# A change to a kernel

A Trainium2 kernel in raw Bass. Each change is traced through the code before it is run; then its result is given, and at the end why.

## The inputs

From the reference program:

~~~python
D_MODEL = 1024
BATCH = 1
SEQ = 256
DEPTH = 1
N_MEM = 256
HEAD_DIM = 64
FOX_HEADS = D_MODEL // HEAD_DIM
FOX_W = FOX_HEADS * HEAD_DIM
SB_HEADS = D_MODEL // HEAD_DIM
SB_W = SB_HEADS * HEAD_DIM
LRU_W = D_MODEL
LRU_BLOCKS = D_MODEL // HEAD_DIM
LRU_BW = LRU_W // LRU_BLOCKS
LRU_CONV = 4
LRU_C = 8.0
MEM_HEADS = 4
MEM_HD = D_MODEL // MEM_HEADS
MEM_W = MEM_HEADS * MEM_HD
N_BRANCH = 4
BRANCH_W = D_MODEL
D_FF = ((8 * D_MODEL // 3 + 255) // 256) * 256
FFN_CONV = 3
Q_BLOCK = 128
EPS = 1e-6
N_IN = 3 * FOX_W + FOX_HEADS + 2 * LRU_W + 3 * SB_W + MEM_W + N_BRANCH * D_MODEL
DEPTH_2 = 2
GRID_W = 64
CTX_LEN = 256
BRANCH_W_2 = 512
NA_HEADS = 8
NA_DH = BRANCH_W_2 // NA_HEADS
NA_WIN_R = 8
NA_WIN_C = 16
DA_HEADS = 4
DA_DH = 64
DA_VD = 2 * DA_DH
DA_QK = DA_HEADS * 2 * DA_DH
GM_GROUPS = 4
GM_CHUNK = 128
GM_GW = BRANCH_W_2 // GM_GROUPS
N_BRANCH_2 = 3
N_EXPERTS = 16
EC_CAPACITY = 2
EXPERT_FF = 1024
ROPE_THETA = 10000.0
ROPE_AXIS = DA_DH // 2
N_MOD = 6
def setup_inputs(seed=0):
    out = dict(first_inputs(seed))
    for name, value in second_inputs(seed + 1).items():
        if name != "x":
            out[name + "_2"] = value
    return out
def setup_inputs(seed=0):
    import zlib
    import numpy as np
    out = dict(_drawn_inputs(seed))
    spreads = {}
    factors = {'attn_norm_g': 5.416,
     'mem_norm_g': 8.0,
     'fox_q_norm_g': 8.0,
     'fox_k_norm_g': 8.0,
     'lru_conv_b': 4.619,
     'lru_b_a': 21.411,
     'lru_b_x': 8.0,
     'mem_q_norm_g': 8.0,
     'mem_k_norm_g': 8.0,
     'b_gate': 8.0,
     'ffn_norm_g': 4.198,
     'ffn_conv_b': 8.0,
     'g_norm1_2': 3.32,
     'g_norm2_2': 4.277,
     'na_rpb_2': 25.742,
     'da_lam_q1_2': 7.172,
     'da_lam_k1_2': 8.0,
     'da_lam_q2_2': 5.335,
     'da_lam_k2_2': 43.196,
     'da_subln_g_2': 25.078,
     'gm_ln_g_2': 5.86,
     'gm_ln_b_2': 8.0,
     'gm_b_s_2': 3.535}
    for name, (base, spread) in spreads.items():
        noise = np.random.default_rng([zlib.crc32(name.encode()), seed]).standard_normal(out[name].shape)
        drawn = base * np.exp(spread * noise) if base else spread * noise
        out[name] = jnp.asarray(drawn.astype(out[name].dtype))
    for name, factor in factors.items():
        out[name] = (out[name] * factor).astype(out[name].dtype)
    return out
~~~

## The kernel

This version passes the check below. Parts that the changes do not touch are left out, as marked.

~~~python
from contextlib import ExitStack, contextmanager
import numpy as np
import concourse.bass as bass
from concourse import mybir
F32 = mybir.dt.float32
F32R = mybir.dt.float32r
ACT = mybir.ActivationFunctionType
ALU = mybir.AluOpType
AX = mybir.AxisListType
P = 128
D = 1024
DC = D // P
T = 256
# ... lines 14 to 19 left out
BW = 512
BC = BW // P
# ... lines 22 to 29 left out
R = 4
PIECE = 1024
WORDS = 2 * PIECE
AHEAD = 3
NB = 8
# ... lines 35 to 63 left out
TILE = DC * 512
# ... lines 65 to 67 left out
STREAM_WORDS = (6 + 4 + 6 + 6 + 16 + 2 + FC // 2) * TILE + FC * D \
    + LAYERS * ((12 + 8) * TILE + 3 * 2 * (TILE + BC * 512) + (2 + 6 * EXPERTS) * TILE) \
# ... lines 70 to 75 left out
EXPERTS_AT = []
PIECES = STREAM_WORDS // PIECE
BLOCK_PIECES = ((6 + 4 + 6 + 6 + 16 + 2 + FC // 2) * TILE + FC * D) // PIECE
MERGE_PIECES = 3 * 2 * (TILE + BC * 512) // PIECE + 2 * TILE // PIECE
MIX_PIECES = (8 * TILE + 3 * 2 * (TILE + BC * 512) + 2 * TILE) // PIECE
# ... lines 81 to 87 left out
def _mark():
    at = 22 * 4
    def steps(part, slots, split):
        nonlocal at
        for slot in slots:
            at += split
            if ada_step(part, slot):
                RAW[at:at + 2] = ADA
                at += 2
                if ada_step(part, slot)[2] == DC - 1:
                    ADA_LAST[ada_step(part, slot)[:2]] = at - 1
    steps(0, range(32), 2)
    at += BLOCK_PIECES - 22 * 4 - 64
    for layer in range(LAYERS):
# ... lines 102 to 110 stand in the diff
    assert at == PIECES
def expert_at(layer, e, i):
    return EXPERT_PIECES * e + i - 2 * sum(x < (e, i) for x in AHEAD_OF[layer])
_mark()
SPLIT_AT = [p for p in range(PIECES) if RAW[p] == SPLIT]
SPLIT_NO = np.concatenate([[0], np.cumsum(RAW == SPLIT)])
GPS_LOW = np.zeros(PIECES + 64, bool)
def _mark_low():
    split = np.array(SPLIT_AT)
    block = 226
    layer = MIX_PIECES
    for lo, hi in ((24, 40), (88, 152), *((block + l * layer + 12, block + l * layer + 32) for l in range(LAYERS)),
                   (block + 32, block + 35)):
        GPS_LOW[split[lo:hi]] = True
_mark_low()
class Cursor:
    def __init__(self, who):
# ... lines 128 to 132 left out
        self.ring = list(range(NB))
        self.turn = 0
        self.uses = [0] * NB
# ... lines 136 to 140 left out
    def base(self, kind):
        return self.rounds.get(kind, 0)
# ... lines 143 to 157 left out
    def set_ring(self, banks):
        while len(self.places) < self.g:
            self.place(len(self.places))
        assert len(self.places) == self.g, (self.who, len(self.places), self.g)
        self.ring, self.turn = list(banks), 0
# ... lines 163 to 176 left out
def build(nc, a, out):
    ctx = ExitStack()
    with ctx:
        sb = lambda name, shape: ctx.enter_context(nc.sbuf_tensor(name, shape, F32))
        sem = lambda name: ctx.enter_context(nc.semaphore(name))
        with ExitStack() as place:
            ring = place.enter_context(nc.sbuf_tensor("ring", [P, R, WORDS], F32))
# ... lines 184 to 186 left out
        ring_lo = ctx.enter_context(nc.sbuf_tensor("ring_lo", [P, R, WORDS], F32R))
# ... lines 188 to 226 left out
        landed = [sem(f"landed{s}") for s in range(R)]
# ... lines 228 to 230 left out
        bank_full = [sem(f"bank_full{b}") for b in range(NB)]
        bank_free = [sem(f"bank_free{b}") for b in range(NB)]
# ... lines 233 to 313 left out
        placed = sem("placed")
# ... lines 315 to 328 left out
        def loop(eng, cur, n, pieces=0, banks=0, steps=None, steps_per=0):
            assert pieces % (2 * R) == 0 and banks % NB == 0
            p0, g0, ahead = cur.p, cur.g, cur.s - cur.p
            with eng.Fori(0, n) as i:
                cur.i, cur.pieces_per, cur.banks_per = i, pieces, banks // NB
# ... lines 334 to 354 left out
        def split_hi(act, cur):
            no, slot, at = int(SPLIT_NO[cur.s]), cur.s // 2 % R, cur.s % 2 * PIECE
            act.wait_ge(landed[slot], cur.piece_use(cur.s, 1, 16, 2 * R))
# ... lines 358 to 363 left out
        def split_lo(eng, cur):
            no, slot, at = int(SPLIT_NO[cur.s]), cur.s // 2 % R, cur.s % 2 * PIECE
# ... lines 366 to 378 left out
        def split_ahead(eng, cur):
            while True:
                while RAW[cur.s] and cur.s < PIECES:
                    cur.s += 1
                if cur.s >= PIECES or SPLIT_NO[cur.s] >= SPLIT_NO[cur.p] + AHEAD or cur.s > cur.p + 2 * R - 2:
# ... lines 384 to 393 left out
        def next_piece(eng, cur, n=1):
# ... lines 395 to 402 left out
        def raw_piece(pe, cur):
            slot, at = cur.p // 2 % R, cur.p % 2 * PIECE
            assert RAW[cur.p]
            pe.wait_ge(landed[slot], 16 * (cur.p // (2 * R) + 1))
# ... lines 407 to 423 left out
        def piece_of(pe, cur):
            assert RAW[cur.p] == SPLIT
            j, slot, at = int(SPLIT_NO[cur.p]) % 4, cur.p // 2 % R, cur.p % 2 * PIECE
# ... lines 427 to 433 left out
        def bank_parts(pe, cur, parts, turn=False):
# ... lines 435 to 446 left out
        def read_bank(eng, cur, mine, op, piece=False):
# ... lines 448 to 456 left out
        def skip_fm(eng, cur, banks, kc=DC):
            for j in range(banks):
                read_bank(eng, cur, False, None, piece=(kc == DC or j % 2 == 1))
        def fm_banks(pe, cur, moving, n, banks, kc=DC, ready=None):
            for c in range(banks):
# ... lines 462 to 464 left out
                for k in range(kc):
                    block = c * kc + k
# ... lines 467 to 471 left out
                    last = three(ps[:, b, 0:n], (hi[:, at], lo[:, at]), moving(k), k == 0, k == kc - 1)
                    if block % 8 == 7 and k < kc - 1:
# ... lines 474 to 498 left out
        def copies(eng, who, cur, dst, banks, n, scale=1.0, func=None, tm=False, first=0):
# ... lines 500 to 547 left out
        def att_pe(pe, cur, at, also=lambda slot: None):
            nk, n, per = at["nk"], at["n"], at["per"]
            kc = nk // P
# ... lines 551 to 565 left out
            def turn(r, j):
# ... lines 567 to 572 left out
                for a in chunks[j]:
                    for k in range(kc):
# ... lines 575 to 580 left out
            def product(r):
# ... lines 582 to 585 left out
                for at_ in range(0, len(parts), width):
                    for j in range(kc):
                        for rows, col, pairs in parts[at_:at_ + width]:
                            last = nc.tensor.matmul(ps[rows, at["y_bank"] + col // 512, col % 512:col % 512 + T], *pairs[j],
                                                    start=(j == 0), stop=(j == kc - 1))
# ... lines 591 to 615 left out
        def att_act(act, cur, steps, at, also=lambda slot: None):
            nk, n, per = at["nk"], at["n"], at["per"]
            kc = nk // P
# ... lines 619 to 667 left out
        def att_dve(dve, cur, steps, at, also=lambda slot: None):
# ... lines 669 to 717 left out
        def pair_att(n, nk, q, q0, k, k0, v, v0, y, y0, per, bias=None, diff=False):
            kc = nk // P
# ... lines 720 to 722 left out
            def pv(r):
                if diff:
                    return [(slice(0, P), 0, [(v[:, v0 + k_, r * P:(r + 1) * P], pt_all[:, 0, k_, :])
                                                 for k_ in range(kc)])]
                return [(slice(64 * a, 64 * a + 64), 0,
                         [(v[:, v0 + k_, r * P + 64 * a:r * P + 64 * a + 64], pt_all[:, a, k_, :])
                          for k_ in range(kc)]) for a in range(2)]
# ... lines 730 to 735 left out
        Y2 = wk(10496, 3, BC, 2 * T)
        NAB = wk(16640, 4, 2, 2, T)
        K2, V2, Q2 = wk(6400, BC, 2 * T), wk(8448, 4, BW), Y2[:, 0]
        K3, V3, Q3 = Y2[:, 2], wk(16640, 4, BW), Y2[:, 1]
# ... lines 740 to 747 left out
        def turn_in_read(eng, who, cur, tiles, col0, behind=None):
# ... lines 749 to 814 left out
        def main_norm_act(act, cur, steps, n, shift=None, split=True, streams=None):
# ... lines 816 to 840 left out
        def main_norm_dve(dve, cur, steps, n, gain, shift=None, split=True, streams=None, between=lambda: None):
# ... lines 842 to 873 left out
        def norm_ready(pe, cur, n, streams=None):
# ... lines 875 to 894 left out
        def head_norm(parts, chunks, width):
            at, placed = 0, []
            for j, (x, n, gain, post) in enumerate(parts):
                placed.append((x[:, :, 0:n], wk(2048 * j, chunks, n), slice(at, at + n // P), gain, post))
                at += n // P
            return dict(parts=placed, tiles=at, chunks=chunks, width=width, cols=2 * max(chunks * P // width, 1) if width >= P else HEADS)
# ... lines 901 to 905 left out
        def head_norm_pe(pe, cur, h, ahead=lambda: None, between=lambda: None):
# ... lines 907 to 928 left out
        def head_norm_act(act, cur, steps, h, after_squares=lambda: None, ahead=lambda: None, between=lambda: None):
# ... lines 930 to 940 left out
        def qk_written(eng, cur, behind=0):
            for g in (cur.g - behind - 2, cur.g - behind - 1):
                eng.wait_ge(bank_free[cur.bank(g)], cur.bank_use(1, g))
        def head_norm_dve(dve, cur, steps, h, ahead=lambda: None, between=lambda: None):
# ... lines 945 to 978 left out
        def v_pe(pe, cur, kv=0):
# ... lines 980 to 1321 left out
                if i == 15:
                    dve.wait_ge(lru_root, 1)
                    steps(nc.vector.tensor_tensor(LI, LI, LR, ALU.mult))
                if 16 <= i < 20:
                    for c in (2 * i - 32, 2 * i - 31):
                        ins = nc.vector.tensor_tensor_scan(LXC[:, c, :], LA[:, c, :], LI[:, c, :], 0.0, ALU.mult, ALU.add)
                    steps(ins)
                if i == 20:
                    steps(nc.vector.tensor_tensor(LY, LXC, LG, ALU.mult))
                sb_piece_read(dve, "dve", cur, i)
                if i < DC:
                    skip_banks(cur, 1)
# ... lines 1334 to 1342 stand in the diff
                if ada is not None:
                    ada_pe(pe, cur, ada, slot)
                slot += 1
            for i in range(branches):
                for h in range(2):
                    for _ in range(2):
                        two_pieces(in_a()(n), DC)
                    if h == 0:
                        pe.wait_ge(y_lo, cur.base("y") + 1 + i)
                    for _ in range(kc // 4):
                        two_pieces(lambda k: (yh[:, k, :], yl[:, k, :]), kc)
            if ada is not None:
                ada_pe(pe, cur, ada, slot)
            cur.add("y", branches)
# ... lines 1357 to 1364 left out
        def merge_act(act, cur, branches, kc, n, y, bias):
            yh, _ = y_split(kc, n)
            for i in range(branches):
                for h in range(2):
                    act.wait_ge(gate_used, cur.base("merge") + 1 + h + i * 2)
                    if h == 0:
                        nc.scalar.activation(yh, y[:, i, :, 0:n], ACT.Copy).then_inc(y_hi, 1)
                    for j in range(4):
                        def op(bank, j=j):
                            b = {} if bias is None else {"bias": bias(i, 4 * h + j)}
                            return nc.scalar.activation(GATE[:, j, 0:n], bank[:, 0:n], ACT.Sigmoid, **b)
                        read_bank(act, cur, True, op, piece=True)
                    last = (i, h) == (branches - 1, 1)
                    if last:
                        for c in range(4):
                            mix_hi_act(c, n)
                    for j in range(4):
                        read_bank(act, cur, False, None, piece=(kc == DC or j % 2 == 1))
                        if last and j > 0:
# ... lines 1384 to 1392 stand in the diff
                    ada_dve(dve, cur, ada, slot)
                slot += 1
            steps(nc.vector.memset(MIXT[:, :, 0:n], 0.0))
            dve.drain().then_inc(gate_used, 1)
            cur.add("merge", 1)
            for i in range(branches):
                dve.wait_ge(y_hi, cur.base("y") + 1 + i)
                nc.vector.tensor_tensor(yl, y[:, i, :, 0:n], f32(yh), ALU.subtract).then_inc(y_lo, 1)
                for h in range(2):
                    for _ in range(2):
                        skip_fm(dve, cur, 2)
                        behind_two()
                    dve.wait_ge(bank_free[cur.bank(cur.g - 1)], cur.bank_use(1, cur.g - 1))
                    for j in range(4):
                        def op(bank, j=j):
                            steps(nc.vector.tensor_tensor(GATE[:, j, 0:n], GATE[:, j, 0:n], bank[:, 0:n], ALU.mult))
                            m = MIXT[:, 4 * h + j, 0:n]
                            return nc.vector.tensor_tensor(m, m, GATE[:, j, 0:n], ALU.add)
                        read_bank(dve, cur, True, op, piece=(kc == DC or j % 2 == 1))
                        if (j + 1) * kc % (2 * DC) == 0:
                            behind_two()
                    dve.drain().then_inc(gate_used, 1)
            if ada is not None:
                ada_dve(dve, cur, ada, slot)
            cur.add("merge", 2 * branches)
            cur.add("y", branches)
# ... lines 1419 to 1430 left out
        def out_dve(dve, cur, n, gain=None):
# ... lines 1432 to 1450 left out
        def up_loop(eng, cur, tile_, steps=None, per=0):
# ... lines 1452 to 1506 left out
        def down_read(eng, cur, read, behind=None):
# ... lines 1508 to 1527 left out
        def ada_pe(pe, cur, merge, slot):
            if slot > 0 and ada_step(merge, slot - 1) and ada_step(merge, slot - 1)[2] == DC - 1:
                n = ADA_NO[ada_step(merge, slot - 1)[:2]]
                pe.wait_ge(ada_taken, n + 1)
                pick = ident.rearrange("p (q r) -> p q r", q=4)[:, :, 0:2]
                for c in range(4):
                    last = nc.tensor.matmul(ps[:, 6 + n % 2, 8 * c:8 * c + 8], ROWS[:, c * P:(c + 1) * P], pick, start=True, stop=True)
                last.then_inc(ada_turned, 1)
            if not ada_step(merge, slot):
                return
            layer, g, k = ada_step(merge, slot)
            n = ADA_NO[layer, g]
            if k == 0:
                pe.wait_ge(cs_ready, 1)
                if n >= 2:
                    pe.wait_ge(ada_added, n - 1)
            for q in range(4):
                if q % 2 == 0:
                    piece = raw_piece(pe, cur)
                last = nc.tensor.matmul(ps[32 * q:32 * q + 32, 6 + n % 2, :], CS[:, k, :], piece[:, q % 2 * 512:q % 2 * 512 + 512],
                                        start=(k == 0), stop=(k == DC - 1))
                if (k, q) == (DC - 1, 3):
                    assert cur.p - 1 == ADA_LAST[layer, g]
                    last.then_inc(ada_full, 1)
                elif q % 2 == 1:
                    raw_used(last, cur)
        def ada_dve(dve, cur, merge, slot):
            if slot > 0 and ada_step(merge, slot - 1) and ada_step(merge, slot - 1)[2] == DC - 1:
                layer, g, _ = ada_step(merge, slot - 1)
                n, lo = ADA_NO[layer, g], layer * MODC + 16 * g
                dve.wait_ge(ada_turned, n + 1)
                b = ada_par[:, lo:lo + 16].rearrange("p (q c) -> p c q", q=4).unsqueeze(3).to_broadcast([P, 4, 4, 2])
                mod = MOD[:, lo:lo + 16, :].rearrange("p (q c) s -> p c q s", q=4)
                nc.vector.tensor_tensor(mod, ps[:, 6 + n % 2, 0:32].rearrange("p (c q s) -> p c q s", c=4, q=4), b, ALU.add)\
                    .then_inc(ada_added, 1)
            if ada_step(merge, slot) and ada_step(merge, slot)[2] == DC - 1:
                n = ADA_NO[ada_step(merge, slot)[:2]]
                dve.wait_ge(ada_full, n + 1)
                dve.sem_inc(piece_used[ADA_LAST[ada_step(merge, slot)[:2]] % 4], 1)
                if n > 0:
                    dve.wait_ge(ada_turned, n)
                nc.vector.tensor_copy(ROWS[:, :], ps[:, 6 + n % 2, :]).then_inc(ada_taken, 1)
# ... lines 1570 to 1573 left out
        def proj2_pe(pe, cur, nq, ready):
            first_banks(pe, cur, in_a()(2 * T), 2 * T, ready)
            fm_banks(pe, cur, in_a()(2 * T), 2 * T, BC - 3)
            fm_banks(pe, cur, in_a()(nq), nq, BC)
# ... lines 1578 to 1586 left out
        na_x = [pair_att(4, 2 * T, Q2, 0, K2, 0, V2, 0, Y2[:, 0], 0, per, bias=na_bias) for per in NA_PER]
        na_ctx = pair_att(4, T, Q2, T, K2, T, V2, 2, Y2[:, 0], T, 2)
        da_x = [pair_att(4, 2 * T, Q3, 0, K3, 0, V3, 0, Y2[:, 1], 0, per, diff=True) for per in DA_PER]
        da_ctx = pair_att(4, T, Q3, T, K3, T, V3, 2, Y2[:, 1], T, 1, diff=True)
# ... lines 1591 to 1620 left out
        def qk3(i, nq):
            return (Q3, nq, HD ** -0.5) if i < BC else (K3, 2 * T, 1.0)
        def rope_pe(pe, cur, i, piece_g):
            x, _, _ = qk3(i, T)
            pe.wait_ge(bank_free[cur.bank(piece_g)], cur.bank_use(1, piece_g))
            bank_parts(pe, cur, [(P, 0, T, [(cst("swap"), x[:, i % BC, 0:T])])])
        def rope_dve(dve, cur, steps, i):
            x = qk3(i, T)[0][:, i % BC, 0:T]
# ... lines 1629 to 1633 left out
        def proj3_pe(pe, cur, slot, nq):
            if 1 <= slot <= 2 * BC:
                rope_pe(pe, cur, slot - 1, cur.g - 1)
            if slot == 2 * BC:
                lam_pe(pe, cur)
            if slot < 2 * BC:
                n = qk3(slot, nq)[1]
                fm_banks(pe, cur, in_a()(n), n, 1)
        def proj3_act(act, cur, slot, nq):
            if 1 <= slot <= 2 * BC:
                skip_banks(cur, 1)
            if slot == 2 * BC:
                lam_act(act, cur)
            if slot < 2 * BC:
                x, n, scale = qk3(slot, nq)
                copies(act, "act", cur, lambda j: x[:, j, 0:n], 1, n, scale, first=slot % BC)
        def proj3_dve(dve, cur, steps, slot, nq, lam_init):
            if 1 <= slot <= 2 * BC:
                rope_dve(dve, cur, steps, slot - 1)
            if slot == 2 * BC:
                skip_banks(cur, 1)
                lam_dve(dve, cur, steps, lam_init, cur.g - 1)
            if slot < 2 * BC:
                x, n, scale = qk3(slot, nq)
                copies(dve, "dve", cur, lambda j: x[:, j, 0:n], 1, n, scale, first=slot % BC)
        def value_of(slot, nq):
            if nq == T:
                return slot - 2 * BC if slot >= 2 * BC and slot < 2 * BC + 4 else None
# ... lines 1662 to 1688 left out
        def da_norm(n, lam_init):
            return head_norm([(Y2[:, 1], n, lambda c: p2("subln"), 1.0 - lam_init)], BC, P)
# ... lines 1691 to 1694 left out
        def gmlp_pe(pe, cur, tt, layer, lam_init):
            if layer == 0:
                for slot in range(4):
                    ada_pe(pe, cur, 1, slot)
            def behind_sums():
                if layer == 0:
                    for slot in range(4, DC):
                        ada_pe(pe, cur, 1, slot)
# ... lines 1703 to 1707 left out
            for m in range(tt):
                g = cur.g - tt
                pe.wait_ge(bank_free[cur.bank(g)], cur.bank_use(1, g))
                bank_parts(pe, cur, [(P, c * P, P, [(GU[:, m, c * P:(c + 1) * P], ident)]) for c in range(BC)], turn=True)
# ... lines 1712 to 1723 left out
        def gmlp_dve(dve, cur, steps, tt, layer, lam_init):
# ... lines 1725 to 1730 left out
            def layer_norm():
# ... lines 1732 to 1739 left out
                if layer == 0:
                    ada_dve(dve, cur, 1, DC - 1)
# ... lines 1742 to 1755 left out
        def gmlp_mix_act(act, cur, tt):
            skip_banks(cur, tt)
            for m in range(tt):
                read_bank(act, cur, True, lambda bank, m=m: nc.scalar.activation(
                    Y2[:, 2, :, m * P:(m + 1) * P], bank.rearrange("p (c t) -> p c t", c=BC), ACT.Copy))
        XIN = wk(0, DC, EXPERTS, 2, CAP)
        YE = wk(8192, 2, 4, D)
        H2 = [YE[:, m // 2, m % 2, :] for m in range(4)]
        GT = wk(16384, 2, 4, T)
        PH = wk(18432, 4, EXPERTS * CAP)
        AFF = small[:, 0:64].rearrange("p (m e) -> p m e", m=4)
        H2_HI, H2_LO = (A[:, j].rearrange("p k t -> p (k t)").rearrange("p (m d) -> p m d", m=4) for j in range(2))
        ONE = WKR[:, 18432:18432 + 4 * EXPERTS * CAP].rearrange("p (m e) -> p m e", m=4)
        HID, SG = wk(18432, 2, 512), wk(18432 + 1024, 512)
        HIDT = wk(18432 + 1536, 4, P)
        AUX = wk(4224, 8)
        AFFW = wk(4352, 2, 64)
# ... lines 1773 to 1794 stand in the diff
            def token_rows(i):
                m, h = i // 2, i % 2
                bank_parts(pe, cur, [(P, c * P, P, [(HF[:, 4 * h + c, m * P:(m + 1) * P], ident)])
# ... lines 1798 to 1834 stand in the diff
            act.wait_ge(aff_logits, cur.base("route") + 1)
            skip_banks(cur, 1)
            nc.scalar.activation(AFF[:, 0:tt, :], AFF[:, 0:tt, :], ACT.Exp).then_inc(aff_exp, 1)
            for i in range(2 * tt):
                if i == ROWS_FIRST:
                    skip_banks(cur, 1)
                m, h = i // 2, i % 2
                read_bank(act, cur, True, lambda bank, m=m, h=h: nc.scalar.activation(
                    H2[m][:, h * 512:(h + 1) * 512], bank, ACT.Copy))
                if h == 1:
                    act.wait_ge(bank_free[cur.bank(cur.g - 1)], cur.bank_use(1, cur.g - 1))
                    nc.scalar.activation(H2_HI[:, m, :], H2[m], ACT.Copy).then_inc(h2_hi, 1)
            skip_banks(cur, 1)
            for s in range(st):
                for c in range(DC):
                    read_bank(act, cur, c % 2 == 0, lambda bank, s=s, c=c: nc.scalar.activation(
                        XIN[:, c, :, s, :], bank.rearrange("p (e i) -> p e i", e=EXPERTS), ACT.Copy))
            for s in range(st):
                for half in range(2):
                    read_bank(act, cur, True, lambda bank, s=s, half=half: nc.scalar.activation(
                        GT[:, s, 2 * half:2 * half + 2, :], bank.rearrange("p (g t) -> p g t", g=2), ACT.Copy))
            cur.add("route", 1)
# ... lines 1857 to 1869 stand in the diff
            steps(dve.drain())
            nc.vector.memset(AFFW[:, :, :], 0.0)
            nc.vector.memset(UNIT[0:64, :], 1.0)
            steps(nc.vector.memset(PLACE[0:64, :], 0.0))
            wide = lambda x: x.unsqueeze(2).to_broadcast([P, tt, 16])
            g = cur.g
            dve.wait_ge(bank_full[cur.bank(g)], cur.bank_use(1, g))
            lg = ps[:, cur.bank(g), 0:16 * tt].rearrange("p (m e) -> p m e", m=tt)
            steps(nc.vector.tensor_reduce(aux, lg, AX.X, ALU.max))
            read_bank(dve, cur, True, lambda bank: nc.vector.tensor_tensor(aff, lg, wide(aux), ALU.subtract))
            dve.drain().then_inc(aff_logits, 1)
            dve.wait_ge(aff_exp, cur.base("route") + 1)
# ... lines 1882 to 1891 left out
            row = ps[0:rows, b, 0:T]
            for j in range(CAP // 8):
                steps(nc.vector.max(TOP[0:rows, j, :], row))
                ins = nc.vector.match_replace(LEFT[0:rows, :], TOP[0:rows, j, :], row, -1.0)
                if j == 0:
                    ins.then_inc(bank_free[b], 1)
                    dve.wait_ge(bank_free[b], use)
                else:
                    steps(ins)
                row = LEFT[0:rows, :]
            skip_banks(cur, 1 + 2 * tt - ROWS_FIRST)
            steps(nc.vector.tensor_scalar(PICK[0:rows, :], row, 0.0, None, ALU.is_lt))
# ... lines 1904 to 1911 stand in the diff
            one_hot = ONE.rearrange("p m (e s) -> p m e s", e=EXPERTS)
            ph = PH.rearrange("p m (e s) -> p m e s", e=EXPERTS)
            for m in range(tt):
                at = place[:, m // 2, m % 2, 0:EXPERTS].unsqueeze(2).to_broadcast([P, EXPERTS, CAP])
                ins = nc.vector.tensor_tensor(one_hot[:, m], slots, at, ALU.is_equal)
            ins.then_inc(onehot, 1)
# ... lines 1918 to 1925 stand in the diff
                        XIN[:, c, :, s, :], bank.rearrange("p (e i) -> p e i", e=EXPERTS)))
            for b in range(NB):
                dve.wait_ge(bank_full[b], cur.used(b))
            for m in range(tt):
# ... lines 1930 to 1938 stand in the diff
        def halves_pe(pe, cur, layer, e, part, lhs, bank, k):
            i = DC * part + k
            ahead = (e, i - i % 2) in AHEAD_OF[layer]
            piece = ahead_piece(pe, layer, AHEAD_OF[layer].index((e, i - i % 2)), i) if ahead else raw_piece(pe, cur)
            for n in range(2):
                last = nc.tensor.matmul(ps[64 * n:64 * n + 64, bank, :], lhs, piece[:, n * 512:n * 512 + 512],
                                        start=(k == 0), stop=(k == DC - 1))
            if k < DC - 1 and not ahead:
                raw_used(last, cur)
            return last
        def add_group_pe(pe, cur, st, g, chunks, banks, n):
            pe.wait_ge(moe_saved[0], n - n % 4)
# ... lines 1951 to 1965 left out
        def experts_pe(pe, cur, st, layer):
            e0 = cur.base("moe")
            assert cur.p == EXPERTS_AT[layer]
# ... lines 1969 to 2093 left out
        def _(sp):
# ... lines 2095 to 2100 left out
            for j in range(R):
                load(j, j)
            def one_load(t):
                q = 2 * (t - R) + 1
                sp.wait_ge(piece_used[q % 4], q // 4 + 1)
                load(t, t % R)
            def run(t, end):
                while t % R:
                    one_load(t)
                    t += 1
                turns = (end - t) // R
                with sp.Fori(0, turns) as i:
                    for j in range(R):
                        q = 2 * j + 1
                        sp.wait_ge(piece_used[q % 4], i * 2 + (q // 4 + 1 + (t // R - 1) * 2))
                        load(i * R + (t + j), j)
                for u in range(t + turns * R, end):
                    one_load(u)
            def come_ahead(layer):
                sp.wait_ge(stage_done, 4 * OUT_DONE[layer])
                for j in range(AHEAD_NO[layer]):
                    sp.dma_start(ahead_place(j), a["ahead"][layer, j]).then_inc(ahead_landed[j], 16)
            run(R, EXPERTS_AT[0] // 2 - 4)
            come_ahead(0)
            run(EXPERTS_AT[0] // 2 - 4, EXPERTS_AT[1] // 2 + 4)
            come_ahead(1)
            run(EXPERTS_AT[1] // 2 + 4, N_SLOTS)
        @block.tensor
        def _(pe):
            cur = Cursor("pe")
            pe.wait_ge(first_loads, 16 * 3)
            turn_in_pe(pe, cur, XIN_TM, range(4))
            pe.wait_ge(const_load, 16)
            norm_sums_pe(pe, cur, SQ_TURN, 2 * T)
            barrier(pe, cur)
            norm_spread_pe(pe, cur, 2 * T)
            qk_pe(pe, cur, ready=norm_ready(pe, cur, 2 * T, streams=1))
            forget_pe(pe, cur)
            head_norm_pe(pe, cur, fox_norm, ahead=lambda: v_pe(pe, cur), between=lambda: v_pe(pe, cur))
            barrier(pe, cur)
            cur.set_ring((6, 7))
            fox_pe(pe, cur, lambda i: fm_banks(pe, cur, in_a()(T), T, 1))
            barrier(pe, cur)
            cur.set_ring(range(NB))
            lru_pe(pe, cur)
            barrier(pe, cur)
            cur.set_ring((6, 7))
            sb_pe(pe, cur)
            barrier(pe, cur)
            cur.set_ring(range(NB))
# ... lines 2151 to 2154 left out
            cur.set_ring(range(6))
            merge_pe(pe, cur, 4, DC, T, ada=0)
            cur.set_ring(range(NB))
# ... lines 2158 to 2168 left out
            for layer in range(LAYERS):
                n = T if layer == LAYERS - 1 else 2 * T
                norm_spread_pe(pe, cur, 2 * T)
                proj2_pe(pe, cur, n, ready=norm_ready(pe, cur, 2 * T))
                barrier(pe, cur)
                cur.set_ring((6, 7))
                att_pe(pe, cur, na_x[layer], also=lambda i: (proj3_pe(pe, cur, i, n), value_pe(pe, cur, i, n) if n == T else None))
                barrier(pe, cur)
                if n > T:
                    att_pe(pe, cur, na_ctx, also=lambda i: value_pe(pe, cur, i, n))
                    barrier(pe, cur)
                att_pe(pe, cur, da_x[layer], also=lambda i: gated_pe(pe, cur, i, n // P))
                barrier(pe, cur)
                if n > T:
                    att_pe(pe, cur, da_ctx, also=lambda i: gated_pe(pe, cur, 5 + i, n // P))
                    barrier(pe, cur)
# ... lines 2185 to 2199 stand in the diff
                barrier(pe, cur)
                scatter_pe(pe, cur, n // T)
                norm_sums_pe(pe, cur, SQ_BACK, n)
                barrier(pe, cur)
            norm_spread_pe(pe, cur, T)
            barrier(pe, cur)
            turn_out_pe(pe, cur)
            barrier(pe, cur)
            ended.append((cur.stage, cur.p, cur.g))
        @block.scalar
        def _(act):
            cur = Cursor("act")
            steps = Steps(act, act_step)
# ... lines 2213 to 2233 left out
            cur.set_ring((6, 7))
            fox_act(act, cur, lambda i: lru_projection(act, "act", cur, i))
            barrier(act, cur)
            cur.set_ring(range(NB))
# ... lines 2238 to 2240 left out
            cur.set_ring((6, 7))
            sb_act(act, cur, steps)
            barrier(act, cur)
            cur.set_ring(range(NB))
# ... lines 2245 to 2251 left out
            cur.set_ring(range(6))
            merge_act(act, cur, 4, DC, T, YT, lambda i, c: p1("b_gate", i * DC + c))
            cur.set_ring(range(NB))
# ... lines 2255 to 2264 left out
            for layer in range(LAYERS):
# ... lines 2266 to 2271 left out
                cur.set_ring((6, 7))
                att_act(act, cur, steps, na_x[layer],
                        also=lambda i: (proj3_act(act, cur, i, n), value_read(act, "act", cur, i, n) if n == T else None))
                barrier(act, cur)
                if n > T:
                    att_act(act, cur, steps, na_ctx, also=lambda i: value_read(act, "act", cur, i, n))
                    barrier(act, cur)
                att_act(act, cur, steps, da_x[layer], also=lambda i: gated_read(act, "act", cur, i, n // P))
                barrier(act, cur)
                if n > T:
                    att_act(act, cur, steps, da_ctx, also=lambda i: gated_read(act, "act", cur, 5 + i, n // P))
                    barrier(act, cur)
                cur.set_ring(range(6) if layer == 0 else range(NB))
                gmlp_act(act, cur, steps, n // P, layer, 0.0)
# ... lines 2286 to 2296 stand in the diff
                route_act(act, cur, steps, n // T)
                barrier(act, cur)
                cur.set_ring(range(NB))
                experts_act(act, cur, n // T, layer)
                barrier(act, cur)
                for c in range(DC):
                    skip_banks(cur, 1)
                    square_act(act, cur, SQ_BACK, n, c, cur.g - 1)
                table(steps, ACT.Sqrt)
                barrier(act, cur)
            main_norm_act(act, cur, steps, T, split=False)
            barrier(act, cur)
# ... lines 2309 to 2314 left out
        def _(dve):
# ... lines 2316 to 2330 left out
            cur.set_ring((6, 7))
            fox_dve(dve, cur, steps, lambda i: lru_projection(dve, "dve", cur, i))
            barrier(dve, cur)
            cur.set_ring(range(NB))
# ... lines 2335 to 2337 left out
            cur.set_ring((6, 7))
            sb_dve(dve, cur, steps)
            barrier(dve, cur)
            cur.set_ring(range(NB))
# ... lines 2342 to 2346 left out
            cur.set_ring(range(6))
            merge_dve(dve, cur, steps, 4, DC, T, YT, ada=0)
            cur.set_ring(range(NB))
# ... lines 2350 to 2359 left out
            for layer in range(LAYERS):
# ... lines 2361 to 2368 left out
                cur.set_ring((6, 7))
                att_dve(dve, cur, steps, na_x[layer],
                        also=lambda i: (proj3_dve(dve, cur, steps, i, n, lam_init), value_read(dve, "dve", cur, i, n) if n == T else None))
                barrier(dve, cur)
                if n > T:
                    att_dve(dve, cur, steps, na_ctx, also=lambda i: value_read(dve, "dve", cur, i, n))
                    barrier(dve, cur)
                att_dve(dve, cur, steps, da_x[layer], also=lambda i: gated_read(dve, "dve", cur, i, n // P))
                barrier(dve, cur)
                if n > T:
                    att_dve(dve, cur, steps, da_ctx, also=lambda i: gated_read(dve, "dve", cur, 5 + i, n // P))
                    barrier(dve, cur)
                cur.set_ring(range(6) if layer == 0 else range(NB))
# ... lines 2382 to 2397 stand in the diff
                barrier(dve, cur)
                scatter_dve(dve, cur, n // T, layer)
                if layer + 1 < LAYERS:
                    dve.wait_ge(loads, 16 * LOADS["par"][layer + 1])
                    gmod_dve(dve, steps, "g1", 6 * (layer + 1) + 1)
                barrier(dve, cur)
            main_norm_dve(dve, cur, steps, T, lambda c, s: p2("g_final", c), split=False)
            barrier(dve, cur)
            skip_banks(cur, 4)
            barrier(dve, cur)
            ended.append((cur.stage, cur.p, cur.g))
            assert len(set(ended)) == 1, ended
# ... lines 2410 to 2484 left out
def _stream(x):
# ... lines 2486 to 2501 left out
    def ada(merge, slot):
        step = ada_step(merge, slot)
        if step:
            l, g, k = step
            put(_rows(x["w_ada_2"][l][128 * k:128 * k + 128, 2048 * g:2048 * g + 2048]))
# ... lines 2507 to 2517 left out
    for n in range(4):
        for h in range(2):
            for j, w, at in ((0, w_in, g0 + n * D), (1, w_in, g0 + n * D), (2, x["w_branch"][0, n], 0), (3, x["w_branch"][0, n], 0)):
                at += h * 512 + j % 2 * 256
                fm(w, at, at + 256)
                ada(0, 8 * n + 4 * h + j)
    fm(x["w_out"][0], 0, D)
    for j in range(FC // 2):
        fm(x["w_up"][0], j * 256, (j + 1) * 256)
        fm(x["w_up"][0], FF + j * 256, FF + (j + 1) * 256)
    fm(x["w_down"][0], 0, D)
    for l in range(LAYERS):
        w = x["w_in_2"][l]
        for at, f in ((0, fm), (4, fm), (1, tm), (5, fm), (2, fm), (3, wide), (7, wide), (6, wide)):
            f(w, at * BW, (at + 1) * BW)
        if l == 0:
            for slot in range(DC):
                ada(1, slot)
        for n in range(3):
            for h in range(2):
# ... lines 2538 to 2548 stand in the diff
                for t in range(w.shape[1] // WORDS):
                    words = w[:, WORDS * t:WORDS * (t + 1)]
                    if (e, DC * i + 2 * t) in AHEAD_OF[l]:
                        ahead[l, AHEAD_OF[l].index((e, DC * i + 2 * t))] = words
                    else:
                        put(words)
    assert sum(w.shape[1] for w in parts) == STREAM_WORDS, (sum(w.shape[1] for w in parts), STREAM_WORDS)
    stream = np.zeros((N_SLOTS, P, WORDS), np.float32)
    at = 0
    for w in parts:
        while w.shape[1]:
            n = min(WORDS - at % WORDS, w.shape[1])
# ... lines 2561 to 2659 left out
~~~

## The check

Each version is built for the chip and then run in the instruction-level simulator with its race detector on. The run must end, and the outputs must be finite and agree with the reference within bounds. A version can fail by a data race, a semaphore race, a deadlock, NaN or inf, wrong values, a read of memory that it has not written, or a refusal by the build. The simulator fills memory that was never written with NaN and refuses most reads of bytes that still belong to an earlier tile. The race detector takes semaphore waits and drains, with what follows from them, as order. Queue order serves between TensorE's matmuls and transposes, except in the row-tile case below; on another engine it does not order a compute instruction's write after an earlier compute instruction's read, whatever the distance. It also counts as data races, when nothing orders them, two engines on one PSUM bank and 32-partition quadrant, reads included; two matmuls from different row tiles of one tiling mode into one bank and quadrant; and two Pool instructions in which different Q7 cores both read or both write the same 16 partitions, the cores being counted from each operand's start partition. A wait on an engine's compute instruction covers its earlier compute instructions. Most reads of SBUF or PSUM bytes last written under another tensor's name are refused, padding included.

## Change 1, to the kernel above

~~~diff
--- before.py
+++ after.py
@@ -102,9 +102,10 @@
         at += MIX_PIECES - MERGE_PIECES
         if layer == 0:
             steps(1, range(DC), 0)
-        at += MERGE_PIECES
-        if layer == 0:
-            steps(1, range(DC, 3 * DC), 0)
+            steps(1, range(DC, DC + 18), 2)
+            at += MERGE_PIECES - 36
+        else:
+            at += MERGE_PIECES
         EXPERTS_AT.append(at)
         RAW[at:at + EXPERTS_PIECES[layer]] = EXPERT
         at += EXPERTS_PIECES[layer]
@@ -1334,9 +1335,8 @@
         def y_split(kc, n):
             v = WKR[:, 6400:6400 + 4096].rearrange("p (s k t) -> p s k t", s=2, k=kc)
             return v[:, 0, :, 0:n], v[:, 1, :, 0:n]
-        def merge_pe(pe, cur, branches, kc, n, ada=None):
+        def merge_pe(pe, cur, branches, kc, n, ada=None, slot=0):
             yh, yl = y_split(kc, n)
-            slot = 0
             def two_pieces(moving, kc):
                 nonlocal slot
                 fm_banks(pe, cur, moving, n, 2 * DC // kc, kc)
@@ -1384,9 +1384,8 @@
                             act.wait_ge(bank_free[cur.bank(cur.g - 2)], cur.bank_use(1, cur.g - 2))
                             mix_hi_act(3 + j, n)
             cur.add("merge", 2 * branches + 1)
-        def merge_dve(dve, cur, steps, branches, kc, n, y, ada=None):
+        def merge_dve(dve, cur, steps, branches, kc, n, y, ada=None, slot=0):
             yh, yl = y_split(kc, n)
-            slot = 0
             def behind_two():
                 nonlocal slot
                 if ada is not None:
@@ -1773,22 +1772,17 @@
         LEFT, TOP, PICK, PLACE = wk(4608, T), wk(4480, 4, 8), wk(4864, T), wk(5120, T)
         UNIT = wk(5376, T)
         ROWS_FIRST = 3
-        def route_pe(pe, cur, st, ada):
+        def route_pe(pe, cur, st):
             tt = 2 * st
             wr = p2("w_router", 0, DC * 16).rearrange("p (k e) -> p k e", k=DC)
-            step = {-1: 8, 3: 9, 5: 10}
             b = cur.bank()
             if cur.taken_before():
                 pe.wait_ge(bank_free[b], cur.bank_use())
-            if ada:
-                ada_pe(pe, cur, 1, step[-1])
             for k in range(DC):
                 pe.wait_ge(hf_done, cur.base("hf") + st * (k + 1))
                 for m in range(tt):
                     last = nc.tensor.matmul(ps[:, b, 16 * m:16 * m + 16], HF[:, k, m * P:(m + 1) * P], wr[:, k, :],
                                             start=(k == 0 and m == 0), stop=(k == DC - 1 and m == tt - 1))
-                if ada and k in step:
-                    ada_pe(pe, cur, 1, step[k])
             last.then_inc(bank_full[b], 1)
             cur.g += 1
             cur.add("hf", st * DC)
@@ -1798,37 +1792,24 @@
                                      for c in range(4)], turn=True)
             for i in range(ROWS_FIRST):
                 token_rows(i)
-            if ada:
-                ada_pe(pe, cur, 1, 11)
             pe.wait_ge(affinities, cur.base("route") + 1)
             bank_parts(pe, cur, [(64, m * P, P, [(AFFW[:, m, :], ident)]) for m in range(2)], turn=True)
             for i in range(ROWS_FIRST, 2 * tt):
                 token_rows(i)
-            if ada:
-                for slot in range(12, 16):
-                    ada_pe(pe, cur, 1, slot)
             pe.wait_ge(placed, cur.base("route") + 1)
             bank_parts(pe, cur, [(P, m * 64, 64, [(PLACE[0:64, m * P:(m + 1) * P], ident[0:64, 0:64])]) for m in range(2)], turn=True)
-            if ada:
-                for slot in range(16, 18):
-                    ada_pe(pe, cur, 1, slot)
             pe.wait_ge(onehot, 2 * cur.base("route") + 1)
             for s in range(st):
                 pe.wait_ge(h2_lo, cur.base("h2") + 2 * s + 2)
                 for c in range(DC):
                     bank_parts(pe, cur, [(P, 0, 512, [(part[:, 2 * s + m, c * P:(c + 1) * P], ONE[:, 2 * s + m, :])
                                                       for m in range(2) for part in (H2_HI, H2_LO)])])
-                    at = DC * s + c
-                    if ada and at % 2 == 1 and at < 12:
-                        ada_pe(pe, cur, 1, 18 + at // 2)
             cur.add("h2", tt)
             pe.wait_ge(onehot, 2 * cur.base("route") + 2)
             for s in range(st):
                 for half in range(2):
                     bank_parts(pe, cur, [(P, g_ * T + m * P, P, [(PH[:, 2 * s + m, (2 * half + g_) * P:(2 * half + g_ + 1) * P], ident)])
                                          for g_ in range(2) for m in range(2)], turn=True)
-            if ada:
-                ada_pe(pe, cur, 1, 24)
             cur.add("route", 1)
         def route_act(act, cur, steps, st):
             tt = 2 * st
@@ -1857,13 +1838,15 @@
         def route_pool(pool, cur, st):
             for m in range(2 * st):
                 pool.wait_ge(h2_hi, cur.base("h2") + m + 1)
+                if m == 2:
+                    pool.wait_ge(placed, cur.base("route") + 1)
                 nc.gpsimd.tensor_tensor(H2_LO[:, m, :], H2[m], f32(H2_HI[:, m, :]), ALU.subtract).then_inc(h2_lo, 1)
             cur.add("h2", 2 * st)
             if st == 1:
                 pool.wait_ge(onehot, 2 * cur.base("route") + 1)
                 nc.gpsimd.memset(XIN[:, :, :, 1, :], 0.0).then_inc(no_context, 1)
             cur.add("route", 1)
-        def route_dve(dve, cur, steps, st, ada):
+        def route_dve(dve, cur, steps, st):
             tt = 2 * st
             aff = AFF[:, 0:tt, :]
             aux = AUX[:, 0:tt]
@@ -1904,8 +1887,6 @@
             steps(nc.vector.tensor_tensor_scan(PLACE[0:rows, :], UNIT[0:rows, :], PICK[0:rows, :], 0.0, ALU.mult, ALU.add))
             steps(nc.vector.tensor_tensor(PLACE[0:rows, :], PLACE[0:rows, :], PICK[0:rows, :], ALU.mult))
             nc.vector.tensor_scalar(PLACE[0:rows, :], PLACE[0:rows, :], -1.0, None, ALU.add).then_inc(placed, 1)
-            if ada:
-                ada_dve(dve, cur, 1, 15)
             dve.wait_ge(bank_full[cur.bank()], cur.bank_use(1))
             place = ps[:, cur.bank(), 0:P].rearrange("p (m s e) -> p s m e", m=2, s=2)
             slots = cst("slots").unsqueeze(1).to_broadcast([P, EXPERTS, CAP])
@@ -1918,8 +1899,6 @@
             dve.wait_ge(onehot, 2 * cur.base("route") + 1)
             dve.sem_inc(bank_free[cur.bank()], 1)
             skip_banks(cur, 1)
-            if ada:
-                ada_dve(dve, cur, 1, 16)
             for s in range(st):
                 for c in range(DC):
                     read_bank(dve, cur, c % 2 == 1, lambda bank, s=s, c=c: nc.vector.tensor_copy(
@@ -1930,9 +1909,6 @@
                 ins = nc.vector.tensor_tensor(ph[:, m], f32(one_hot[:, m]), AFF[:, m, :].unsqueeze(2).to_broadcast([P, EXPERTS, CAP]),
                                               ALU.mult)
             ins.then_inc(onehot, 1)
-            if ada:
-                ada_dve(dve, cur, 1, 23)
-                ada_dve(dve, cur, 1, 24)
             skip_banks(cur, 2 * st)
             cur.add("route", 1)
         ROWS_E = 2 * CAP
@@ -2185,15 +2161,15 @@
                 cur.set_ring(range(6) if layer == 0 else range(NB))
                 gmlp_pe(pe, cur, n // P, layer, 0.0)
                 barrier(pe, cur)
+                cur.set_ring(range(NB) if layer else range(6))
+                merge_pe(pe, cur, 3, BC, n, ada=None if layer else 1, slot=DC)
                 cur.set_ring(range(NB))
-                merge_pe(pe, cur, 3, BC, n)
                 out_pe(pe, cur, n)
-                cur.set_ring(range(6) if layer == 0 else range(NB))
                 norm_sums_pe(pe, cur, SQ_MIX, n)
                 barrier(pe, cur)
                 assert cur.stage == OUT_DONE[layer], cur.stage
                 norm_spread_pe(pe, cur, n)
-                route_pe(pe, cur, n // T, ada=layer == 0)
+                route_pe(pe, cur, n // T)
                 barrier(pe, cur)
                 cur.set_ring(range(NB))
                 experts_pe(pe, cur, n // T, layer)
@@ -2286,11 +2262,11 @@
                 gmlp_mix_act(act, cur, n // P)
                 table(steps, ACT.Sigmoid)
                 barrier(act, cur)
+                cur.set_ring(range(NB) if layer else range(6))
+                merge_act(act, cur, 3, BC, n, Y2, None)
                 cur.set_ring(range(NB))
-                merge_act(act, cur, 3, BC, n, Y2, None)
                 out_act(act, cur, n, SQ_MIX)
                 table(steps, ACT.Sqrt)
-                cur.set_ring(range(6) if layer == 0 else range(NB))
                 barrier(act, cur)
                 main_norm_act(act, cur, steps, n, shift=lambda c, s: MOD[:, layer * MODC + 3 * DC + c, s:s + 1], split=False)
                 table(steps, ACT.Exp)
@@ -2382,16 +2358,14 @@
                 gmlp_dve(dve, cur, steps, n // P, layer, lam_init)
                 gmlp_mix_dve(dve, cur, steps, n // P)
                 barrier(dve, cur)
+                cur.set_ring(range(NB) if layer else range(6))
+                merge_dve(dve, cur, steps, 3, BC, n, Y2, ada=None if layer else 1, slot=DC)
                 cur.set_ring(range(NB))
-                merge_dve(dve, cur, steps, 3, BC, n, Y2)
                 out_dve(dve, cur, n, gain=lambda c, s: MOD[:, layer * MODC + 2 * DC + c, s:s + 1])
                 gmod_dve(dve, steps, "g2", 6 * layer + 4)
-                cur.set_ring(range(6) if layer == 0 else range(NB))
                 barrier(dve, cur)
                 main_norm_dve(dve, cur, steps, n, lambda c, s: gmod[:, c, s:s + 1], split=False)
-                if layer == 0:
-                    ada_dve(dve, cur, 1, 8)
-                route_dve(dve, cur, steps, n // T, ada=layer == 0)
+                route_dve(dve, cur, steps, n // T)
                 barrier(dve, cur)
                 cur.set_ring(range(NB))
                 experts_dve(dve, cur, n // T, layer)
@@ -2538,11 +2512,12 @@
                 lo = 8 * BW + n * D + h * 512
                 for j in range(2):
                     fm(w, lo + 256 * j, lo + 256 * j + 256)
+                    if l == 0:
+                        ada(1, DC + 6 * n + 3 * h + j)
                 fm(x["w_branch_2"][l, n], h * 512, h * 512 + 512)
+                if l == 0:
+                    ada(1, DC + 6 * n + 3 * h + 2)
         fm(x["w_out_2"][l], 0, D)
-        if l == 0:
-            for slot in range(DC, 3 * DC):
-                ada(1, slot)
         for e in range(EXPERTS):
             for i, name in enumerate(("w_e1_2", "w_e3_2", "w_e2_2")):
                 w = _rows(x[name][l, e]).reshape(P, -1)
~~~

### Trace

1. The diff, in order:
 - `_mark`: layer 0 marks ada slots 8 to 25 with `split` 2 inside the merge, then adds `MERGE_PIECES - 36`. The former 16 ada steps between the out projection and the experts go. This touches `RAW`, `ADA_LAST`, `EXPERTS_AT`.
 - `merge_pe`, `merge_dve`: `slot` becomes a parameter.
 - `route_pe`: every `ada_pe` call goes (slots 8 to 24).
 - `route_pool`: a wait `placed >= base + 1` before row tile m = 2.
 - `route_dve`: calls `ada_dve` 15, 16, 23, 24 go.
 - PE, Activation and Vector programs: ring of six banks for layer 0's merge, all eight from the out projection on; merge gets `ada=1, slot=DC`; `ada_dve(…, 8)` before the route goes.
 - `_stream`: ada words follow each two-piece chunk of the merge; the block after `w_out_2` goes.

2. Do the slot counts agree? In `merge_pe` each (branch, h) makes two calls with kc = 8 and `kc // 4` = 1 call with kc = 4, so 3 slots. Over 3 branches and 2 halves that is 18: slots 8 to 25, then one trailing call with 26. `merge_dve` calls `behind_two()` twice, then at `(j + 1) * kc % 16 == 0`, which for kc = 4 is only j = 3: again 3. The stream uses `DC + 6*n + 3*h + j` for j = 0, 1 and then `+ 2`: for (0,0) 8, 9, 10; for (1,1) 17, 18, 19; for (2,1) 23, 24, 25. The three match.

3. Do the piece counts agree? TILE = 8*512 = 4096 words. One gate half is 4096 words = 4 pieces = 2 slots, and a branch half is 4*512 = 2048 words = 2 pieces = 1 slot. Merge splits: 6*6 = 36 pieces, and `w_out_2` is 2*4096/1024 = 8 pieces, so `MERGE_PIECES` = 44 and the remainder after the marked part is 8. The body of `ada_step` is left out. The old code called slot 24 with no stream words for it, so 24 is empty; 25 and 26 cannot be read here, though the marks and the stream ask the same function about 25. `assert at == PIECES` balances if 25 is empty, 16 live steps having moved without changing the total.

4. Ada hand-offs. Slot 15 (k = 7) falls in branch 1, h = 0, second gate chunk. PE increments `ada_full`. Vector at the same slot waits `ada_full`, increments `piece_used` and copies to `ROWS` with `ada_taken`. PE at slot 16 waits `ada_taken`, turns, and Vector at 16 waits `ada_turned`. Slots 23 and 24 fall in branch 2, h = 1. Both engines call in the same order, and `cur.p - 1 == ADA_LAST` holds because marking places each pair directly after its two split pieces. No cycle appears.

5. Banks 6 and 7. The merge ring is `range(6)`, so ada accumulates in 6 + n % 2 without sharing a bank with merge groups. Afterwards `set_ring(range(NB))` lets the out projection use 6 and 7. Vector's last ada read (slot 24) precedes its last GATE and MIXT steps and `dve.drain().then_inc(gate_used, 1)`. The last chunk of the mix the out projection consumes is finished by those MIXT steps. The exact out waits are left out, so this stays as far as it can be read.

6. `route_pool`'s wait: `placed` is incremented by Vector after the top-k work, which needs the affinities and their transposition. PE does three `token_rows`, then that transposition, before anything that waits on `h2_lo`. PE's first `h2_lo` wait comes after its own `placed` wait. Pool waiting at m = 2 blocks none of these, so it closes.

7. The SP load program is not in the diff. It reads `run(R, EXPERTS_AT[0] // 2 - 4)`, `come_ahead(0)`, then `run(EXPERTS_AT[0] // 2 - 4, …)`. Let E = `EXPERTS_AT[0] // 2`, in ring loads of `WORDS` = 2 pieces. `run(t, end)` issues loads t to end - 1, by `while t % R`, whole turns of R, and `for u in range(t + turns * R, end)`. So loads up to E - 5 are issued before `come_ahead(0)`, whose first instruction is `sp.wait_ge(stage_done, 4 * OUT_DONE[layer])`.

8. What are loads E - 4 to E - 1? Before the change, the 16 ada steps (2 pieces, one load each) sat directly before the experts. Those four loads were the last four ada steps, slots 20 to 23, consumed in `route_pe` after the `OUT_DONE` barrier. The wait could therefore be met: all of `w_out_2` was at E - 20 to E - 17.
 After the change, `at += MERGE_PIECES - 36` adds the 8 out pieces and `EXPERTS_AT.append(at)` follows at once. Loads E - 4 to E - 1 are exactly the 8 pieces of `w_out_2` for layer 0.

9. Is the stage awaited really after the out projection? PE's program runs `out_pe(pe, cur, n)`, `norm_sums_pe`, `barrier(pe, cur)`, then `assert cur.stage == OUT_DONE[layer]`. No barrier is added or removed by the diff, so the constant still names this barrier. The barrier body is left out; the factor 4 fits one increment from each of PE, Activation, Vector and Pool.

10. Running it: SP issues load E - 5 (the last merge chunk, or an ada pair if slot 25 held one) and stands at `stage_done >= 4 * OUT_DONE[0]`. The first out piece lies in load E - 4. `split_hi` on Activation stands at `act.wait_ge(landed[slot], …)` for the use that belongs to E - 4, a count that only SP's unissued DMA raises. PE cannot get its split weight for the out projection, so `out_pe` does not finish, the engines do not complete the barrier, and `stage_done` stays short. SP, being in its own program order, cannot reach the later `run`. The cycle is SP → barrier → PE → Activation → landed → SP.

11. Could another DMA supply those pieces? `come_ahead` loads only `a["ahead"]` into `ahead_place(j)`, and it stands behind the same wait. Initial `load(j, j)` covers loads 0 to 3 only. Nothing else on SP's printed lines fills the ring. Layer 1 differs: its wait follows load E1 + 3, so its out pieces are already issued.

12. Could an earlier fault stop it? Steps 2 to 6 show no build assert that fails and no race in the merge. If slot 25 were not empty, the totals would break at build, but the old layout ended its steps at `3*DC` = 24, which matches groups closing at 7, 15 and 23. The merge itself should run, and layer 0's out projection is where every schedule stops. The forecast is a deadlock between the load queue and the out stage.

Verdict before the run: it deadlocks (chance of passing: 3 in 100).

### Result

The version deadlocked.

~~~text
DeadlockException: Deadlock detected!
simulate(): machine quiescent with 16 timeline(s) still parked — deadlock:
  core 0 I-114: parked on SemWait { wait: SyncWait { sync_type: semaphore, id: 139, ant_name: Some("stage_done"), wait_mode: sem_ge_imm, wait_value: Some(68), wait_reg: None }, receive_overhead_ns: 0 }
  core 0 I-17032: parked on SemWait { wait: SyncWait { sync_type: semaphore, id: 103, ant_name: Some("landed3"), wait_mode: sem_ge_imm, wait_value: Some(784), wait_reg: None }, receive_overhead_ns: 4 }
  core 0 I-20552: parked on SemWait { wait: SyncWait { sync_type: semaphore, id: 106, ant_name: Some("hi_done2"), wait_mode: sem_ge_imm, wait_value: Some(74), wait_reg: None }, receive_overhead_ns: 7 }
  core 0 I-22209: parked on SemWait { wait: SyncWait { sync_type: semaphore, id: 171, ant_name: Some("mix_hi"), wait_mode: sem_ge_imm, wait_value: Some(9), wait_reg: None }, receive_overhead_ns: 35 }
[cut]
~~~

## Trying a fix

Steps 7 to 10 found it: 68 is 4 * `OUT_DONE[0]`, so 17; `landed3` at 784 is 16 * 49, load 3 + 4 * 48 = 195, the E - 4 of step 8. The bound in both layer 0 `run` calls must become E, before `come_ahead(0)`.

~~~diff
--- before.py
+++ after.py
@@ -2097,7 +2097,7 @@
                 for j in range(AHEAD_NO[layer]):
                     sp.dma_start(ahead_place(j), a["ahead"][layer, j]).then_inc(ahead_landed[j], 16)
-            run(R, EXPERTS_AT[0] // 2 - 4)
+            run(R, EXPERTS_AT[0] // 2)
             come_ahead(0)
-            run(EXPERTS_AT[0] // 2 - 4, EXPERTS_AT[1] // 2 + 4)
+            run(EXPERTS_AT[0] // 2, EXPERTS_AT[1] // 2 + 4)
             come_ahead(1)
             run(EXPERTS_AT[1] // 2 + 4, N_SLOTS)
~~~

All four loads of `w_out_2` now precede the stage wait. Load E - 1 waits only for the use of load E - 5, a merge piece, so no new cycle arises. Both bounds move together, so no load is lost or repeated. Expert loads still follow the wait. The remaining risk is a fault behind the deadlock, in the reuse of banks 6 and 7, or in the left-out waits; the block's merge has likely the same shape. Chance of passing: 84 in 100.

The patched version passed the check.

The run confirms that the stage wait of layer 0 is met once loads E - 4 to E - 1 are issued before it, and no second fault showed; the patched version was not run on a chip. The patch cures the fault and keeps the whole change. The first try's "must become E" is too strong: by the ring's arithmetic a later common bound, up to the `+ 4` of layer 1, should also do. Loads E to E + 3 still stand behind the stage wait, as before.

## Why change 1 failed

A queue that issues in program order may stand at a stage wait only after every load of its own that is needed to reach that stage. This follows from SP's program order in the code. Before the change, the last four ada steps filled the distance of 4 loads, and they were used only in the route, past the barrier; that content protected the lines, not the bound itself. The same in-order wait would hang a chip.

The trace in hindsight. The trace's forecast was right, and the passing run of the patched version bears it out. Steps 7, 8 and 10 decided it, and they hold. Slot 25, left open in steps 3 and 10, is empty: the stream total holds 12 ada tiles per layer, or 48 steps over both parts. The version before the change placed all of them without slot 25, so a live slot 25 would have failed `assert at == PIECES` in the new layout. With 48 steps E is 199, which agrees with the parked load 195. Step 12 was wrong that the merge itself should run. Activation issues `mix_hi_act` in the last half of `merge_act`, and the parked wait for `mix_hi` at 9 fits the first chunk of layer 0, after the block's eight. So Activation, which splits up to `AHEAD` pieces ahead, most likely stopped for load E - 4 while still inside the merge; the bodies of `read_bank` and `mix_hi_act` are left out. The cycle is the same. Steps 9 and 10 rested on the left-out barrier and `split_hi` users; the meaning of the factor 4 was a guess, and the parked wait value does not test it, since the code multiplies by 4 whatever the factor means.

To carry over. When words move within a streamed weight order, recompute what each fixed offset in the loader's program now points at, and check that no load behind a stage wait is needed to reach that stage.
